# A change to a kernel

A Trainium2 kernel in Tile. Each change is traced through the code before it is run; then its result is given, and at the end why.

## The inputs

From the reference program:

~~~python
D_MODEL = 1024
BATCH = 1
SEQ = 512
DEPTH = 1
D_CONV = D_MODEL // 2
CONV_WIDTH = 31
GROUP_DIM = 64
N_HEADS = 8
N_KV_HEADS = 2
HEAD_DIM = 64
D_ATTN = N_HEADS * HEAD_DIM
D_KV = N_KV_HEADS * HEAD_DIM
WINDOW = 128
BLOCK = 128
D_IN = 2 * D_CONV + D_ATTN + 2 * D_KV
N_GROUPS = 4
EXPERTS_PER_GROUP = 8
N_EXPERTS = N_GROUPS * EXPERTS_PER_GROUP
TOP_K = 2
D_EXPERT = D_MODEL // 4
ALPHA = (2.0 * DEPTH) ** 0.25
BETA = (8.0 * DEPTH) ** -0.25
EPS = 1e-5
NEG_INF = -1e30
kernel_name = "hymba_conformer_swa_sink_hmoe_deepnorm_adaln"
_drawn_inputs = setup_inputs
def setup_inputs(seed: int = 0) -> dict:
    key = jax.random.key(seed)
    ks = jax.random.split(key, 32)
    L, D = DEPTH, D_MODEL
    nrm = lambda k, shp, s: jax.random.normal(k, shp, jnp.float32) * s
    col_scale = jnp.concatenate([
        jnp.full((2 * D_CONV,), BETA), jnp.ones((D_ATTN + D_KV,)), jnp.full((D_KV,), BETA)])
    return {
        "x": nrm(ks[0], (BATCH, SEQ, D), 1.0),
        "c": nrm(ks[1], (BATCH, D), 1.0),
        "w_ada": nrm(ks[2], (L, D, 6 * D), 0.5 * D ** -0.5),
        "b_ada": nrm(ks[3], (L, 6 * D), 0.02),
        "w_in": nrm(ks[4], (L, D, D_IN), D ** -0.5) * col_scale,
        "b_in": nrm(ks[5], (L, D_IN), 0.02),
        "conv_w": nrm(ks[6], (L, CONV_WIDTH, D_CONV), CONV_WIDTH ** -0.5),
        "conv_b": nrm(ks[7], (L, D_CONV), 0.02),
        "conv_ln_g": 1.0 + nrm(ks[8], (L, D_CONV), 0.02),
        "conv_ln_b": nrm(ks[9], (L, D_CONV), 0.02),
        "conv_out_g": 1.0 + nrm(ks[10], (L, D_CONV), 0.02),
        "sinks": nrm(ks[11], (L, N_HEADS), 0.5),
        "attn_out_g": 1.0 + nrm(ks[12], (L, D_ATTN), 0.02),
        "w_out": nrm(ks[13], (L, D_CONV + D_ATTN, D), (D_CONV + D_ATTN) ** -0.5 * BETA),
        "b_out": nrm(ks[14], (L, D), 0.02),
        "ln1_g": 1.0 + nrm(ks[15], (L, D), 0.02),
        "ln1_b": nrm(ks[16], (L, D), 0.02),
        "w_router_group": nrm(ks[17], (L, D, N_GROUPS), D ** -0.5),
        "b_router_group": nrm(ks[18], (L, N_GROUPS), 0.01),
        "w_router_expert": nrm(ks[19], (L, D, N_EXPERTS), D ** -0.5),
        "b_router_expert": nrm(ks[20], (L, N_EXPERTS), 0.01),
        "w_gate": nrm(ks[21], (L, N_EXPERTS, D, D_EXPERT), D ** -0.5 * BETA),
        "w_up": nrm(ks[22], (L, N_EXPERTS, D, D_EXPERT), D ** -0.5 * BETA),
        "w_down": nrm(ks[23], (L, N_EXPERTS, D_EXPERT, D), D_EXPERT ** -0.5 * BETA),
        "ln2_g": 1.0 + nrm(ks[24], (L, D), 0.02),
        "ln2_b": nrm(ks[25], (L, D), 0.02),
    }
def setup_inputs(seed=0):
    import zlib
    import numpy as np
    out = dict(_drawn_inputs(seed))
    spreads = {}
    factors = {'b_ada': 4.806,
     'b_in': 5.545,
     'conv_b': 7.882,
     'conv_ln_g': 8.0,
     'conv_ln_b': 8.0,
     'conv_out_g': 8.0,
     'sinks': 8.0,
     'attn_out_g': 8.0,
     'b_out': 8.0,
     'ln1_g': 2.848,
     'ln1_b': 2.85,
     'w_router_group': 4.556,
     'b_router_group': 8.0,
     'w_router_expert': 4.519,
     'b_router_expert': 8.0,
     'w_gate': 4.15,
     'w_up': 3.991,
     'w_down': 4.012,
     'ln2_g': 2.859,
     'ln2_b': 2.806}
    for name, (base, spread) in spreads.items():
        noise = np.random.default_rng([zlib.crc32(name.encode()), seed]).standard_normal(out[name].shape)
        drawn = base * np.exp(spread * noise) if base else spread * noise
        out[name] = __import__('jax').numpy.asarray(drawn.astype(out[name].dtype))
    for name, factor in factors.items():
        out[name] = (out[name] * factor).astype(out[name].dtype)
    return out
~~~

## The kernel

This version passes the check below. Parts that the changes do not touch are left out, as marked.

~~~python
from contextlib import ExitStack
import concourse.bass as bass
import concourse.tile as tile
from concourse import mybir
from concourse.masks import make_identity
from concourse._compat import with_exitstack
F32 = mybir.dt.float32
F32R = mybir.dt.float32r
BF = mybir.dt.bfloat16
I32 = mybir.dt.int32
U32 = mybir.dt.uint32
AF = mybir.ActivationFunctionType
# ... lines 13 to 15 left out
P = 128
SEQ = 512
D = 1024
NB = 4
KD = 8
NE = 32
FE = 256
DC = 512
TAPS = 31
ALPHA = 2.0 ** 0.25
# ... lines 26 to 29 left out
def hymba_block(ctx, tc, x, c, w_ada, b_ada, w_in, b_in, conv_w, conv_b, conv_ln_g, conv_ln_b,
# ... lines 31 to 37 left out
    def pool(name, bufs=1, **kw):
        return ctx.enter_context(tc.tile_pool(name=name, bufs=bufs, **kw))
    cst = pool("cst")
# ... lines 41 to 49 left out
    pc1 = p1.enter_context(tc.tile_pool(name="cst1", bufs=1, side="right"))
# ... lines 51 to 56 left out
    def pstp(name):
        return ps.tile([P, 512], F32, tag="tp", name=name, bufs=2)
    def w4(name, dt=F32):
        return pr.tile([P, D], dt, tag="w4", name=name, bufs=4)
# ... lines 61 to 64 left out
    V, S, T, G = nc.vector, nc.scalar, nc.tensor, nc.gpsimd
    class Ring:
# ... lines 67 to 77 left out
        def done(self, n=1):
            self.end += n
            self.pump()
# ... lines 81 to 85 left out
    xacc = cst.tile([P, NB, D], F32, name="xacc")
# ... lines 87 to 91 left out
    rows = {}
# ... lines 93 to 101 left out
        rows[key] = r
# ... lines 103 to 112 left out
        rows[key] = r
# ... lines 114 to 123 left out
    brb = pc1.tile([P, 40], F32, name="brb")
# ... lines 125 to 127 left out
    wr = pc1.tile([P, KD, 40], F32, name="wr")
# ... lines 129 to 131 left out
    l1g = cst.tile([P, KD], F32, name="l1g")
    later_load(l1g, ln1_g[0].rearrange("(p k) -> p k", k=KD))
    l1b = cst.tile([P, KD], F32, name="l1b")
# ... lines 135 to 171 left out
    ident = cst.tile([P, P], F32, name="ident")
# ... lines 173 to 181 left out
    on512 = pc1.tile([P, P], F32, name="on512")
# ... lines 183 to 185 left out
    triu = cst.tile([P, P], BF, name="triu")
    G.affine_select(out=triu, in_=onesb, pattern=[[1, P]], compare_op=ALU.is_gt, fill=0.0,
# ... lines 188 to 190 left out
    G.affine_select(out=maskf[:, 0:128], in_=maskf[:, 0:128], pattern=[[1, P]],
                    compare_op=ALU.is_gt, fill=BIGN, base=0, channel_multiplier=-1)
    G.affine_select(out=maskf[:, 128:256], in_=maskf[:, 128:256], pattern=[[-1, P]],
                    compare_op=ALU.is_ge, fill=BIGN, base=0, channel_multiplier=1)
    maskb = pc1.tile([P, 256], BF, name="maskb")
    G.tensor_copy(maskb, maskf)
    iota1 = cst.tile([P, 512], F32, name="iota1")
    G.iota(iota1, pattern=[[1, 512]], base=0, channel_multiplier=0, allow_small_or_imprecise_dtypes=True)
    iota0 = cst.tile([P, 32], F32, name="iota0")
    G.iota(iota0, pattern=[[1, 32]], base=0, channel_multiplier=0, allow_small_or_imprecise_dtypes=True)
    epst = cst.tile([P, 1], F32, name="epst")
    V.memset(epst, EPS)
    mhalf = cst.tile([P, 1], F32, name="mhalf")
    V.memset(mhalf, -0.5)
    s4 = cst.tile([P, NB, 2, 4], F32, name="s4")
    V.memset(s4, 1.0)
    for k in range(2):
        G.iota(s4[:, :, k, 0], pattern=[[P, NB]], base=1, channel_multiplier=1, allow_small_or_imprecise_dtypes=True)
    tp = pstp("tp_stc")
    T.transpose(tp[:, 0:24], stc, ident[0:24, 0:24])
# ... lines 211 to 213 left out
    S.activation(sil, colc[:, 0:KD], AF.Silu)
    crep = pc1.tile([P, KD, 32], F32, tag="crep", name="crep")
    V.tensor_copy(crep, sil[:, :, None].to_broadcast([P, KD, 32]))
    bsc1 = pc1.tile([P, KD], F32, name="bsc1")
    V.tensor_scalar(bsc1, colc[:, 16:24], 1.0, None, op0=ALU.add)
    col = pc1.tile([P, 64], F32, name="col")
    cw = pc1.tile([P, NB, 32], F32, name="cw")
# ... lines 221 to 223 left out
    def columns():
        tp = pstp("tp_stg")
        T.transpose(tp[:, 0:64], stg, ident[0:64, 0:64])
        V.tensor_copy(col, tp[:, 0:64])
        tp = pstp("tp_cw")
        for g in range(4):
            T.transpose(tp[:, g * 32:g * 32 + TAPS], cws[:, g * P:(g + 1) * P], ident[:TAPS, :TAPS])
        V.tensor_copy(cw[:, :, 0:TAPS], tp[:, :P].rearrange("p (g t) -> p g t", t=32)[:, :, 0:TAPS])
    xT = ph.tile([P, KD, SEQ], F32, tag="b16", name="xT", bufs=1)
    def x_t(k):
        tp = pstp("tp_x")
        for b in range(NB):
            T.transpose(tp[:, b * P:(b + 1) * P], xacc[:, b, k * P:(k + 1) * P], ident)
        (V.tensor_copy if k % 2 else S.copy)(xT[:, k, :], tp)
    def ada0(acc, a, i):
        t = ck["a0", a, i].rearrange("p (kk v n) -> p kk v n", kk=2, v=2)
# ... lines 240 to 244 left out
        RS.done()
    sh1 = pc1.tile([P, KD], F32, name="sh1")
    sc1 = pc1.tile([P, KD], F32, name="sc1")
    def finish0(acc, a):
        ms = k2("ms0")
        V.tensor_copy(ms, acc)
        pc = pstp("pc0")[:, 0:8]
# ... lines 252 to 254 left out
        ks = slice(4 * a, 4 * a + 4)
        V.tensor_add(sc1[:, ks], pv[:, 1, :], bsc1[:, ks])
        V.tensor_add(sh1[:, ks], pv[:, 0, :], colc[:, 8 + 4 * a:12 + 4 * a])
    hh = pi.tile([P, KD, SEQ], F32R, name="hh")
    hl = pi.tile([P, KD, SEQ], F32R, name="hl")
    def h_hi(k):
        S.activation(hh[:, k, :], xT[:, k, :], AF.Identity, bias=sh1[:, k:k + 1], scale=sc1[:, k:k + 1])
    def h_lo(k):
        V.tensor_scalar(xT[:, k, :], xT[:, k, :], sc1[:, k:k + 1], sh1[:, k:k + 1], op0=ALU.mult, op1=ALU.add)
# ... lines 264 to 267 left out
    vt = pm_.tile([P, NB, P], F32, name="vt")
# ... lines 269 to 275 left out
    def split(u, a):
# ... lines 277 to 280 left out
        for i, src in enumerate(srcs):
            cs = slice(i * w, (i + 1) * w)
            S.activation(hi[:, :, cs], src[:, 4 * a:4 * a + 4, :], AF.Copy)
            V.tensor_sub(lo[:, :, cs], src[:, 4 * a:4 * a + 4, :], hi[:, :, cs].bitcast(F32))
        return hi, lo
    def mm(acc, w, a):
        hi, lo = w
        for i, (l, r) in enumerate(((hi, hh), (lo, hh), (hi, hl))):
# ... lines 289 to 292 left out
    def conv_groups(gs):
        yps = {}
        def v(g, j):
            if j == 0:
                V.tensor_scalar(y[:, g, :], vp[:, g, 0:SEQ], cw[:, g, 0:1], C("cb", g), op0=ALU.mult, op1=ALU.add)
            else:
                V.scalar_tensor_tensor(y[:, g, :], vp[:, g, j:j + SEQ], cw[:, g, j:j + 1], y[:, g, :],
                                       op0=ALU.mult, op1=ALU.add)
        def p(g, j):
            if j == 1:
                yps[g] = pm_.tile([P, SEQ], F32, tag="yp", name="yp", bufs=2)
                S.activation(yps[g], vp[:, g, j:j + SEQ], AF.Copy, scale=cw[:, g, j:j + 1])
                return
            t = pm_.tile([P, SEQ], F32, tag="yt", name="yt", bufs=2)
            S.activation(t, vp[:, g, j:j + SEQ], AF.Copy, scale=cw[:, g, j:j + 1])
            G.tensor_tensor(yps[g], yps[g], t, op=ALU.add)
        def m(g):
            G.tensor_tensor(y[:, g, :], y[:, g, :], yps[g], op=ALU.add)
# ... lines 311 to 318 left out
    held = {}
    def post_ua(g, acc):
        held[g] = acc
    def post_ub(g, acc):
        sg = pm_.tile([P, 512], F32, tag="sg", name="sg", bufs=2)
        S.activation(sg, acc, AF.Sigmoid, bias=C("bu", 4 + g))
        V.scalar_tensor_tensor(vp[:, g, 30:], held[g], C("bu", g), sg, op0=ALU.add, op1=ALU.mult)
        if g % 2:
            conv_groups((g - 1, g))
        RW.done()
    def post_q(j, acc):
        S.activation(qT[:, j, :], acc, AF.Identity, bias=C("bq", j))
        if j == 3:
            RW.done(2)
    def post_k(acc):
        S.activation(kT, acc, AF.Identity, bias=C("bkv", 0))
    def post_v(acc):
        vT = pm_.tile([P, 512], F32, tag="sg", name="vT", bufs=2)
        S.activation(vT, acc, AF.Identity, bias=C("bkv", 1))
        tp = pstp("tp_v")
        for b in range(NB):
            T.transpose(tp[:, b * P:(b + 1) * P], vT[:, b * P:(b + 1) * P], ident)
        V.tensor_copy(vt.rearrange("p b c -> p (b c)"), tp)
        RW.done()
# ... lines 343 to 351 left out
    def later():
        for s in (1, 2):
            acc = psB(f"ada{s}")
            ms = bm[:, s - 1, :]
            for k in range(KD):
# ... lines 357 to 360 left out
                RS.done()
                yield
            V.tensor_add(ms, acc, ms)
            yield
            nc.sync.dma_start(modd[s - 1], ms[0:P:32, :])
            yield
    lat = later()
    def step(n):
        for _ in range(n):
            next(lat, None)
# ... lines 371 to 376 stand in the diff
    w, accs = {}, {}
    h_hi(0)
    h_hi(1)
    h_lo(0)
    w[0, 0] = split(0, 0)
    for k in (2, 3):
        h_hi(k)
# ... lines 384 to 408 left out
    for i, (u, a) in enumerate(half):
# ... lines 410 to 421 left out
    pr0 = rws.enter_context(tc.tile_pool(name="rows0", bufs=1, side="right", reuse_waits="tile"))
    row = {}
    att = ExitStack()
    pa_ = att.enter_context(tc.tile_pool(name="att", bufs=1, side="right", reuse_waits="tile"))
# ... lines 426 to 438 left out
    def exp_table():
        i = S.preload_act_table_set("natural_log_exp_and_others")
        tc.keep_in_program_order(i)
    def rstd(pm, nm, rt=None):
        if rt is None:
            rt = pa_.tile([P, 512], F32, tag="t2", name=nm, bufs=4)
        S.activation(rt, pm, AF.Ln, bias=epst)
        S.activation(rt, rt, AF.Exp, scale=-0.5)
# ... lines 447 to 450 left out
    def scores(b):
        k0 = 0 if b else 1
        keys = slice((b - 1 + k0) * P, (b + 1) * P)
        mb = maskb[:, None, k0 * P:].to_broadcast([P, 2, 256 - k0 * P])
# ... lines 455 to 466 left out
    def soft(b):
# ... lines 468 to 470 left out
        nm = pa_.tile([P, 8], F32, tag="nm", name="nm", bufs=2)
        es = pa_.tile([P, 8], F32, tag="es", name="es", bufs=2)
        rs = pa_.tile([P, 8], F32, tag="rs", name="rs", bufs=2)
        for h in range(2):
            hs = slice(4 * h, 4 * h + 4)
            for i in (2 * h, 2 * h + 1):
                V.tensor_reduce(nm[:, 2 * i:2 * i + 2], sp[i][:, :, k0 * P:], axis=AX.X, op=ALU.max)
            V.scalar_tensor_tensor(nm[:, hs], nm[:, hs], 0.125, sinkj[:, hs], op0=ALU.mult, op1=ALU.max)
            V.tensor_sub(es[:, hs], sinkj[:, hs], nm[:, hs])
            V.tensor_scalar(nm[:, hs], nm[:, hs], -1.0, None, op0=ALU.mult)
            for i in (2 * h, 2 * h + 1):
                for j in range(2):
                    q = 2 * i + j
                    S.activation(ex[:, i, j, k0 * P:], sp[i][:, j, k0 * P:], AF.Exp, bias=nm[:, q:q + 1],
                                 scale=0.125, accum_out=rs[:, q:q + 1])
            S.activation(es[:, hs], es[:, hs], AF.Exp)
        for h in range(2):
# ... lines 488 to 490 left out
            for i in (2 * h, 2 * h + 1):
                for j in range(2):
                    q = 2 * i + j
                    V.tensor_scalar(ex[:, i, j, k0 * P:], ex[:, i, j, k0 * P:], rs[:, q:q + 1], None, op0=ALU.mult)
        st_[b] = ex
    def values(b):
# ... lines 497 to 499 left out
        for kt in range(k0, 2):
            for s in range(2):
                tp = pstp("tp_p")
                for j in range(4):
                    T.transpose(tp[:, j * P:(j + 1) * P], ex[:, 2 * (j // 2) + s, j % 2, kt * P:(kt + 1) * P], ident)
                pT = pa_.tile([P, 512], F32, tag="pT", name="pT", bufs=4)
                (V.tensor_copy if s else S.copy)(pT, tp)
# ... lines 507 to 512 left out
        sq = pa_.tile([P, 512], F32, tag="t2", name="sqa", bufs=4) if b < NB - 1 else k2("sqa")
        S.activation(sq, po, AF.Square)
        st_[b] = po, sq
    def att_rms(b, rt=None):
        po, sq = st_[b]
        pm = pstp("pm")
        T.matmul(pm, bd, sq, start=True, stop=True)
        rt = rstd(pm, "rta", rt)
        for j in range(4):
            js = slice(j * P, (j + 1) * P)
            V.scalar_tensor_tensor(yA[:, j, b * P:(b + 1) * P], po[:, js], C("ag", j), rt[:, js],
                                   op0=ALU.mult, op1=ALU.mult)
    def conv_mean():
        pm = pstp("lnm")
        for g in range(4):
            T.matmul(pm, on512, y[:, g, :], start=g == 0, stop=g == 3)
        for g in range(4):
            V.tensor_sub(y[:, g, :], y[:, g, :], pm)
            S.activation(vp[:, g, 0:512], y[:, g, :], AF.Square)
    def conv_norm():
        pv = pstp("lnv")
        for g in range(4):
            T.matmul(pv, on512, vp[:, g, 0:512], start=g == 0, stop=g == 3)
# ... lines 536 to 538 left out
    def conv_silu():
        for g in range(4):
            tc.keep_in_program_order(S.activation(y[:, g, :], y[:, g, :], AF.Silu, bias=C("cbb", g), scale=C("cg", g)))
        exp_table()
        for g in range(4):
            S.activation(vp[:, g, 0:512], y[:, g, :], AF.Square)
    def conv_rms():
# ... lines 546 to 549 left out
        for g in range(4):
            rt = rstd(pms[g], "rtr")
            V.scalar_tensor_tensor(y[:, g, :], y[:, g, :], C("cog", g), rt, op0=ALU.mult, op1=ALU.mult)
# ... lines 553 to 582 left out
    values(3)
    att_rms(2)
    step(99)
    row["bo"] = pc1.tile([P, D], F32, tag="bm", name="rbo")
    nc.sync.dma_start(row["bo"], bcast(b_out[0], P))
    row["g1"] = pr0.tile([P, D], F32, tag="rw", name="rg1")
    nc.sync.dma_start(row["g1"], bcast(flat[0, 0:1024], P))
# ... lines 590 to 604 stand in the diff
    mid.close()
    att.close()
    ringB = pool("ringB", NRB, reuse_waits="tile")
    pr = rws.enter_context(tc.tile_pool(name="rows", bufs=1, side="right", reuse_waits="tile"))
    ctx.enter_context(tc.manual_schedule())
    seq = [ringW] * NRW + [ringS] * (NRS - 4) + [ringB] * NRB + [ringS] * 4
    NR = len(seq)
# ... lines 612 to 617 left out
    def load_gu(e, a):
        t = echunk(f"gu{e}_{a}").rearrange("p (m k f) -> p m k f", m=2, k=4)
        for m, w in enumerate((w_gate, w_up)):
# ... lines 621 to 625 left out
        W[e, 2] = t
    loads = []
    for q in range(8):
        for e in [8 * j + q for j in (range(4) if q else (3, 2, 1, 0))]:
            loads += [lambda e=e, a=a: load_gu(e, a) for a in range(2)] + [lambda e=e: load_dn(e)]
    def emit_loads(upto):
        while loads and nck[0] < upto:
# ... lines 633 to 663 stand in the diff
            sx[b, "st"] = small("st", 12)
            sx[b, "xh"] = pr.tile([P, D], F32, name=f"xh{b}")
        po = psA("po")
        for i, k in enumerate([4, 5, 6, 7, 0, 1, 2, 3]):
            if i in mids:
                mids[i]()
            T.matmul(po.rearrange("t (c k) -> t c k", k=4), y[:, k, b * P:(b + 1) * P], wo[k][:, :, 4 * hf:4 * hf + 4],
                     start=i == 0, stop=i == KD - 1)
        xv = sx[b, "xh"].rearrange("t (k p) -> t p k", p=P)[:, :, 4 * hf:4 * hf + 4]
        tv = xacc[:, b, :].rearrange("t (p k) -> t p k", k=KD)[:, :, 4 * hf:4 * hf + 4]
        V.tensor_tensor(xv, po.rearrange("t (c k) -> t c k", k=4), tv, op=ALU.add)
        V.bn_stats(sx[b, "st"][:, hf * 6:(hf + 1) * 6], sx[b, "xh"][:, hf * 512:(hf + 1) * 512])
    def moments(b):
        mv = small("mv", 2)
        V.bn_aggr(mv, sx[b, "st"])
        ve = small("ve", 1)
        V.tensor_scalar(ve, mv[:, 1:2], EPS, None, op0=ALU.add)
        rst = small(f"rst{b}", 1)
        G.tensor_tensor(rst, ve, mhalf, op=ALU.pow)
# ... lines 683 to 691 stand in the diff
        S.activation(xh, xh, AF.Identity, bias=sx[b, "n"][1], scale=sx[b, "n"][0])
        nc.sync.dma_start(xhd[b * P:(b + 1) * P, :], xh)
    def residual1(b):
        tv = xacc[:, b, :].rearrange("t (p k) -> t p k", k=KD)
        G.tensor_tensor(tv, sx[b, "xh"].rearrange("t (k p) -> t p k", p=P),
                        row["lg"].rearrange("t (p k) -> t p k", k=KD), op=ALU.mult)
    def transposed(b, hf):
        xh = sx[b, "xh"]
        if hf == 0:
            sx[b, "xhT"] = pr.tile([P, KD, P], F32, tag="xhT", name="xhT")
        tp = pstp("tp_h")
# ... lines 703 to 710 stand in the diff
        n = len(bs)
        b0 = bs[0]
        lg = small("lg", 40 * n).rearrange("p (b c) -> p b c", b=n)
        for i, b in enumerate(bs):
            V.scalar_tensor_tensor(lg[:, i, :], pls[:, b, :], sx[b, "n"][0], sx[b, "n"][2], op0=ALU.mult, op1=ALU.add)
        g8 = small("g8", 8 * n).rearrange("p (b c) -> p b c", b=n)
        gi = small("gi", 8 * n, U32).rearrange("p (b c) -> p b c", b=n)
        for i in range(n):
            V.max(out=g8[:, i, :], in_=lg[:, i, 0:8])
        for i in range(n):
            V.max_index(gi[:, i, :], g8[:, i, :], lg[:, i, 0:8])
        gf = small("gf", n)
        V.tensor_copy(gf, gi[:, :, 0])
        om = small("om", 4 * n).rearrange("p (b g) -> p b g", b=n)
        V.tensor_tensor(om, iota0[:, None, 0:4].to_broadcast([P, n, 4]), gf[:, :, None].to_broadcast([P, n, 4]),
                        op=ALU.not_equal)
        em = small("em", 32 * n).rearrange("p (b c) -> p b c", b=n)
        for i in range(n):
            V.scalar_tensor_tensor(em[:, i, :].rearrange("p (g e) -> p g e", g=4),
                                   om[:, i, :, None].to_broadcast([P, 4, 8]), BIGN,
                                   lg[:, i, 8:40].rearrange("p (g e) -> p g e", g=4), op0=ALU.mult, op1=ALU.add)
        e8 = small("e8", 8 * n).rearrange("p (b c) -> p b c", b=n)
        ei = small("ei", 8 * n, U32).rearrange("p (b c) -> p b c", b=n)
        for i in range(n):
            V.max(out=e8[:, i, :], in_=em[:, i, :])
        for i in range(n):
            V.max_index(ei[:, i, :], e8[:, i, :], em[:, i, :])
        ef = small("ef", 2 * n)
        V.tensor_copy(ef.rearrange("p (b k) -> p b k", b=n), ei[:, :, 0:2])
        E = Eall[:, 2 * b0:2 * (b0 + n), :]
        V.tensor_tensor(E, iota0[:, None, :].to_broadcast([P, 2 * n, 32]), ef[:, :, None].to_broadcast([P, 2 * n, 32]),
                        op=ALU.is_equal)
        Ev = E.rearrange("p (b k) e -> p b k e", k=2)
        V.tensor_add(Aall[:, b0:b0 + n, :], Ev[:, :, 0, :], Ev[:, :, 1, :])
# ... lines 745 to 752 stand in the diff
            for bb in range(b):
                T.matmul(prk[:, b, :], onesb, Aall[:, bb, :], start=False, stop=bb == b - 1, skip_group_check=True)
    def first_slots(bs):
        n = len(bs)
        b0 = bs[0]
        E = Eall[:, 2 * b0:2 * (b0 + n), :]
        Ev = E.rearrange("p (b k) e -> p b k e", k=2)
        rk = rkall[:, 2 * b0:2 * (b0 + n)]
        rt = k2("rt")[:, 0:64 * n].rearrange("p (b k e) -> p b k e", b=n, k=2)
        V.tensor_mul(rt, Ev, prk[:, b0:b0 + n, None, :].to_broadcast([P, n, 2, 32]))
        V.tensor_reduce(rk, rt.rearrange("p b k e -> p (b k) e"), axis=AX.X, op=ALU.add)
        R = R32[:, 2 * b0:2 * (b0 + n), :]
        V.tensor_tensor(R, iota0[:, None, :].to_broadcast([P, 2 * n, 32]), rk[:, :, None].to_broadcast([P, 2 * n, 32]),
                        op=ALU.is_equal)
        Lt = Ltok[:, 2 * b0:2 * (b0 + n), :]
        V.tensor_tensor(Lt, E, s4[:, b0:b0 + n, :, 0].rearrange("p b k -> p (b k)")[:, :, None]
                        .to_broadcast([P, 2 * n, 32]), op=ALU.mult)
    def slots0(bs):
        for b in bs:
            for k in range(2):
                c = 2 * b + k
                for j in range(4):
                    T.matmul(psl[j * 32:(j + 1) * 32, 0:8], R32[:, c, :], Ltok[:, c, 8 * j:8 * j + 8],
                             start=c == 0, stop=c == 7, tile_position=(0, j * 32), skip_group_check=True)
    def gates(bs):
        n = len(bs)
        b0 = bs[0]
        dd = rt_[b0]
        gs = small("gs", n)
        V.tensor_reduce(gs, dd[:, :, 0:4], axis=AX.X, op=ALU.add)
        es = small("es", n)
        V.tensor_reduce(es, dd[:, :, 4:6], axis=AX.X, op=ALU.add)
        V.tensor_mul(es, es, gs)
        V.reciprocal(es, es)
        w2 = small("w2", 2 * n).rearrange("p (b k) -> p b k", k=2)
        V.tensor_mul(w2, dd[:, :, 4:6], es[:, :, None].to_broadcast([P, n, 2]))
        V.tensor_copy(s4[:, b0:b0 + n, :, 1].bitcast(F32R), w2)
        V.tensor_sub(s4[:, b0:b0 + n, :, 2], w2, s4[:, b0:b0 + n, :, 1])
    def tables(b):
        L = pr.tile([P, 2, 4, 32], F32R, tag="L", name="L", bufs=2)
        Rs = [k2("R", F32R) for k in range(2)]
        for k in range(2):
            V.tensor_tensor(L[:, k], Eall[:, 2 * b + k, None, :].to_broadcast([P, 4, 32]),
                            s4[:, b, k, :, None].to_broadcast([P, 4, 32]), op=ALU.mult)
            V.tensor_scalar(Rs[k], iota1, rkall[:, 2 * b + k:2 * b + k + 1], None, op0=ALU.is_equal)
        def products():
            for k in range(2):
                c = 2 * b + k
                for j in range(4):
                    T.matmul(psl[j * 32:(j + 1) * 32, 8:24], R32[:, c, :], L[:, k, 1:3, 8 * j:8 * j + 8].bitcast(F32),
                             start=False, stop=c == 7, tile_position=(0, j * 32), skip_group_check=True)
                T.matmul(ptab, L[:, k].rearrange("p a e -> p (a e)"), Rs[k], start=c == 0, stop=c == 7,
                         skip_group_check=True)
        return products
    def first_rows(bs):
        n = len(bs)
        cs = slice(2 * bs[0], 2 * (bs[0] + n))
        if n > 2:
            first_rows(bs[:2])
            return first_rows(bs[2:])
        o2 = k2("o2")[:, 0:256 * n].rearrange("p (c j r) -> p c j r", j=4, r=32)
        V.tensor_tensor(o2, Eall[:, cs, :].rearrange("p c (j q) -> p c j q", q=8)[:, :, :, 0:1].to_broadcast([P, 2 * n, 4, 32]),
# ... lines 815 to 822 stand in the diff
    OH = rtt[:, 0:512].rearrange("p (b s) -> p b s", b=NB)
    Eall = rtt[:, 512:768].rearrange("p (c e) -> p c e", e=32)
# ... lines 825 to 832 stand in the diff
    psm = psB("psm")
    prk = psm[:, 0:128].rearrange("p (b e) -> p b e", b=NB)
# ... lines 835 to 867 stand in the diff
        src = xg0[k // 4][:, (k % 4) * P:(k % 4 + 1) * P]
        if k % 2:
            S.activation(xt0[:, k, :], src, AF.Identity, bias=Bc[:, k:k + 1], scale=Gc[:, k:k + 1])
        else:
# ... lines 872 to 878 stand in the diff
    V.tensor_copy(cnt, pcn)
    gu0 = psA("gu0")
    def gate_up0(ks):
        for k in ks:
            for j in range(4):
# ... lines 884 to 897 stand in the diff
    tk2 = cst.tile([P, 32], F32, name="tk2")
    gt2 = cst.tile([P, 32], F32, name="gt2")
    ixa = cst.tile([P, NS], F32, name="ixa")
    idx = cst.tile([P, NS], I32, name="idx")
# ... lines 902 to 909 stand in the diff
    mo = pool("mo", side="right", reuse_waits="tile")
    xgb, xgx = [], []
    for i in range(NX + 2):
        t = (mg if i < 4 else mo).tile([P, D], F32, name=f"xg{i}")
        (xgx if i else xgb).append(t)
    for t in xgb + xgx[:3]:
        G.memset(t, 0.0)
    def gather(slot, t, r=P):
        G.indirect_dma_start(out=t[0:r], out_offset=None, in_=xhd,
                             in_offset=bass.IndirectOffsetOnAxis(ap=idx[0:r, slot:slot + 1], axis=0),
                             bounds_check=SEQ - 1, oob_is_err=False)
# ... lines 921 to 948 stand in the diff
        nc.sync.dma_start(dbg["tk"], tk)
        nc.sync.dma_start(dbg["gt"], gt)
        nc.sync.dma_start(dbg["cnt"], cnt)
    ps1.close()
    pe = pool("pe", space=bass.MemoryType.PSUM, reuse_waits="tile")
    def psR(name):
        return pe.tile([P, 512], F32, tag="r", name=name, bufs=7)
    g2r = mo.tile([P, D], F32, name="g2r")
    nc.sync.dma_start(g2r, bcast(flat[1, 1024:2048], P))
    l1br = tmp[:, 2:4, :].rearrange("p a n -> p (a n)")
    nc.sync.dma_start(l1br, bcast(ln1_b[0], P))
    emit_loads(NR)
    sel2 = mo.tile([P, 64], F32, name="sel2")
    V.tensor_add(sel2, ident[:, 0:64], ident[:, 64:128])
    def to_xt(xg, nm="x", n=P):
        xt = xt0 if nm == "b" else mo.tile([P, KD, P], F32, name="xt" + nm)[:, :, 0:n]
        for hf in range(2):
            tp = psR("tp_g")
            for q in range(4):
                T.transpose(tp[:, q * n:(q + 1) * n], xg[0:n, (4 * hf + q) * P:(4 * hf + q + 1) * P], ident[0:n, 0:n])
            for q in range(4):
                k = 4 * hf + q
                if q < XTA:
                    S.activation(xt[:, k, :], tp[:, q * n:(q + 1) * n], AF.Identity, bias=Bc[:, k:k + 1],
                                 scale=Gc[:, k:k + 1])
                else:
                    V.tensor_scalar(xt[:, k, :], tp[:, q * n:(q + 1) * n], Gc[:, k:k + 1], Bc[:, k:k + 1],
                                    op0=ALU.mult, op1=ALU.add)
        return xt
    def one_hot(tcol):
        oh = mo.tile([P, SEQ], F32R, tag="oh", name="oh", bufs=NOH)
        V.tensor_scalar(oh, iota1, 1.0, tcol, op0=ALU.add, op1=ALU.is_equal)
        return oh
    def fold(e, eng=G):
        eng.tensor_tensor(W[e, 2], W[e, 2], g2r[:, None, :].to_broadcast([P, 2, D]), op=ALU.mult)
    def scaled(pys, gate, g2=False):
        ys = []
        for n in range(2):
            yh = mo.tile([P, 512], F32R, tag="yh", name="yh", bufs=2)
            yl = mo.tile([P, 512], F32R, tag="yl", name="yl", bufs=2)
            if g2:
                t = tmp[:, n, :]
                V.scalar_tensor_tensor(t, pys[n], gate, g2r[:, n * 512:(n + 1) * 512], op0=ALU.mult, op1=ALU.mult)
                S.copy(yh, t)
                V.tensor_sub(yl, t, yh.bitcast(F32))
            else:
                S.activation(yh, pys[n], AF.Copy, scale=gate)
                V.scalar_tensor_tensor(yl, pys[n], gate, yh.bitcast(F32), op0=ALU.mult, op1=ALU.subtract)
            ys.append((yh, yl))
        return ys
    def add(pc, b, n):
        fs = slice(n * 512, (n + 1) * 512)
        V.tensor_add(xacc[:, b, fs], xacc[:, b, fs], pc)
    def combine(oh, ys):
        for n in range(2):
            pcs = [psR("pc") for b in range(NB)]
            for i in range(2):
                for b, pc in enumerate(pcs):
                    T.matmul(pc, oh[:, b * P:(b + 1) * P], ys[n][i], start=i == 0, stop=i == 1)
            for b, pc in enumerate(pcs):
                add(pc, b, n)
    def extra(slot, e, xt):
        at = mo.tile([P, 2, P], F32, tag="at", name="at", bufs=1)
        oh = one_hot(tk[:, slot:slot + 1])
        def a_t(a, k):
            tp = psR("tp_a")
            T.transpose(tp[:, 0:P], a, ident)
            V.tensor_copy(at[:, k, :], tp[:, 0:P])
        gus = [psR("gu0"), psR("gu1")]
        for h in range(2):
            for k in range(KD):
                T.matmul(gus[h][:, 0:FE], xt[:, k, :], W[e, k // 4][:, :, k % 4, h * P:(h + 1) * P],
# ... lines 1021 to 1023 left out
            a = mo.tile([P, P], F32, tag="a", name="a", bufs=2)
            S.activation(a, gus[h][:, 0:P], AF.Silu)
            V.tensor_mul(a, a, gus[h][:, P:FE])
# ... lines 1027 to 1032 left out
        combine(oh, scaled(pys, gt[:, slot:slot + 1], e % 8 in (0, 7)))
    def extra64(e, xt):
        at = mo.tile([P, 2, P], F32, tag="at", name="at", bufs=1)
        oh = one_hot(tk2[:, e:e + 1])
        def part(h):
            gp = psR("gp2")
            for k in range(4):
                for i in range(2):
                    T.matmul(gp[i * 64:(i + 1) * 64, 0:FE], xt[:, 2 * k + i, :],
                             W[e, k // 2][:, :, (2 * k + i) % 4, h * P:(h + 1) * P],
                             start=k == 0, stop=k == 3, tile_position=(0, i * 64))
            gs = mo.tile([P, FE], F32, tag="gs2", name="gs2", bufs=2)
            S.copy(gs, gp[:, 0:FE])
            return gs
        def act(h, gs):
# ... lines 1048 to 1050 left out
            a = mo.tile([P, P], F32, tag="a", name="a", bufs=2)[:, 0:64]
            S.activation(a, ag[:, 0:64], AF.Silu)
# ... lines 1053 to 1062 left out
        combine(oh, scaled(pys, gt2[:, e:e + 1], e % 8 in (0, 7)))
# ... lines 1064 to 1081 left out
        bufs = [xgx[j], xgx[NX]]
# ... lines 1083 to 1103 left out
    def base(q, xt):
        es = [8 * j + q for j in range(4)]
        last = q == 7
        gu = pe.tile([P, 512], F32, name="gub") if q else gu0
        def gate_up(ks, js):
            for k in ks:
                for j in js:
                    T.matmul(gu[j * 32:(j + 1) * 32, :], xt[:, k, j * 32:(j + 1) * 32], W[es[j], k // 4][:, :, k % 4, :],
# ... lines 1112 to 1120 left out
        elif last:
            gate_up(range(KD), range(3))
            more(q, 3, ns[q][3])
            for b in range(NB):
                V.scalar_tensor_tensor(xacc[:, b, :], l1br, ALPHA, xacc[:, b, :], op0=ALU.mult, op1=ALU.add)
            gate_up(range(KD), [3])
            oh = one_hot(tk[:, q:q + 1])
        else:
            oh = one_hot(tk[:, q:q + 1])
# ... lines 1130 to 1138 stand in the diff
                fetch(0, j)
            gather(1, xgb[0])
            for j in (3, 2, 1):
                more(0, j, ns[0][j])
            oh = one_hot(tk[:, q:q + 1])
            nxt = None
        elif last:
# ... lines 1146 to 1148 left out
        at = mo.tile([P, 2, P], F32, name="atb")
        tp = psR("tp_a")
        for k in range(2):
            T.transpose(tp[:, k * P:(k + 1) * P], a[:, k * P:(k + 1) * P], ident)
# ... lines 1153 to 1157 left out
        return nxt, oh, scaled(pys, gt[:, q:q + 1], q in (0, 7))
    def residual(b, n):
        pc = psR("pc")
        T.matmul(pc, ident, xacc[:, b, n * 512:(n + 1) * 512], start=True, stop=False, skip_group_check=True)
# ... lines 1162 to 1179 left out
    for i, src in enumerate((ln2_g[0], ln2_b[0])):
        nc.sync.dma_start(rows2[:, i, :], bcast(src, P))
    def f_small(nm, n):
        return mo.tile([P, n], F32, tag=nm, name=nm, bufs=2)
    def f_add(b):
        G.tensor_tensor(xacc[:, b, :], xacc[:, b, :], rows2[:, 1, :], op=ALU.add)
        nc.sync.dma_start(out[b * P:(b + 1) * P, :], xacc[:, b, :])
    pcs = xt
    for b in range(NB):
        if b >= len(pcs):
            pcs.append([residual(b, n) for n in range(2)])
        st = f_small("stf", 12)
        for n in range(2):
# ... lines 1193 to 1195 left out
            V.bn_stats(st[:, n * 6:(n + 1) * 6], pc)
        mv = f_small("mvf", 2)
        V.bn_aggr(mv, st)
        ve = f_small("vef", 1)
        V.tensor_scalar(ve, mv[:, 1:2], EPS, None, op0=ALU.add)
        rst = f_small("rstf", 1)
        G.tensor_tensor(rst, ve, mhalf, op=ALU.pow)
        if b:
            f_add(b - 1)
        t = xacc[:, b, :]
        for n in range(2):
            fs = slice(n * 512, (n + 1) * 512)
            V.scalar_tensor_tensor(t[:, fs], pcs[b][n], mv[:, 0:1], rows2[:, 0, fs], op0=ALU.subtract, op1=ALU.mult)
        if b < NB - 1:
            S.activation(t, t, AF.Copy, scale=rst)
        else:
            V.scalar_tensor_tensor(t[:, 0:512], t[:, 0:512], rst, rows2[:, 1, 0:512], op0=ALU.mult, op1=ALU.add)
            S.activation(t[:, 512:D], t[:, 512:D], AF.Copy, scale=rst)
            G.tensor_tensor(t[:, 512:D], t[:, 512:D], rows2[:, 1, 512:D], op=ALU.add)
# ... lines 1215 to 1231 left out
def kernel(**inputs):
# ... lines 1233 to 1241 left out
    for i, (shape, dtype) in enumerate(_OUTS):
# ... lines 1243 to 1248 left out
~~~

## The check

Each version is built for the chip and then run in the instruction-level simulator with its race detector on. The run must end, and the outputs must be finite and agree with the reference within bounds. A version can fail by a data race, a semaphore race, a deadlock, NaN or inf, wrong values, a read of memory that it has not written, or a refusal by the build. The simulator fills memory that was never written with NaN and refuses most reads of bytes that still belong to an earlier tile. Tile gives a tile its slot at its first write; tiles of one tag take their slots in the order in which the code first writes them, while other ready work may be reordered; a deadlock over slots is found when the kernel is built.

## Change 1, to the kernel above

~~~diff
--- before.py
+++ after.py
@@ -371,6 +371,8 @@
     accA, accB = psB("ada0a"), psB("ada0b")
     for k in range(KD):
         x_t(k)
+    for b in range(NB):
+        G.tensor_scalar(xacc[:, b, :], xacc[:, b, :], ALPHA, None, op0=ALU.mult)
     for i in range(4):
         ada0(accA, 0, i)
     finish0(accA, 0)
@@ -590,15 +592,34 @@
     for o in range(4):
         t = ck["wo", o].rearrange("p (k n) -> p k n", k=2)
         G.tensor_tensor(t, t, row["g1"][:, None, :].to_broadcast([P, 2, D]), op=ALU.mult)
-    V.tensor_mul(row["bo"], row["bo"], row["g1"])
+    G.tensor_tensor(row["bo"], row["bo"], row["g1"], op=ALU.mult)
     for b in range(NB):
-        V.scalar_tensor_tensor(xacc[:, b, :], xacc[:, b, :], ALPHA, row["bo"], op0=ALU.mult, op1=ALU.add)
+        G.tensor_tensor(xacc[:, b, :], xacc[:, b, :], row["bo"], op=ALU.add)
     row["lg"] = pr0.tile([P, D], F32, tag="rw", name="rlg")
     nc.sync.dma_start(row["lg"], bcast(ln1_g[0], P))
+    S.activation(row["lg"], row["lg"], AF.Copy, scale=ALPHA)
     sh2 = cst.tile([P, KD], F32, name="sh2")
     sc2 = cst.tile([P, KD], F32, name="sc2")
     nc.sync.dma_start(sh2, flat[0, 1024:2048].rearrange("(p k) -> p k", k=KD))
     nc.sync.dma_start(sc2, flat[1, 0:1024].rearrange("(p k) -> p k", k=KD))
+    Gc = cst.tile([P, KD], F32, name="Gc")
+    Bc = cst.tile([P, KD], F32, name="Bc")
+    csb = cst.tile([P, 40], F32, name="csb")
+    V.tensor_scalar(sc2, sc2, 1.0, None, op0=ALU.add)
+    V.tensor_mul(Gc, l1g, sc2)
+    V.tensor_mul(Bc, l1b, sc2)
+    V.tensor_add(Bc, Bc, sh2)
+    pl = pstp("tp_rb")
+    for i, c_ in enumerate((Bc, Gc)):
+        for k in range(KD):
+            T.matmul(pl[0:1, i * 40:(i + 1) * 40], c_[:, k:k + 1], wr[:, k, :], start=k == 0, stop=k == KD - 1)
+    rw2 = cst.tile([1, 80], F32, name="rw2")
+    V.tensor_scalar(rw2, pl[0:1, 0:80], float(DC), None, op0=ALU.mult)
+    pl = pstp("tp_rc")
+    T.matmul(pl[:, 0:80], on512[0:1, :], rw2, start=True, stop=True)
+    V.tensor_add(brb, brb, pl[:, 0:40])
+    V.tensor_copy(csb, pl[:, 40:80])
+    V.tensor_mul(wr, wr, Gc[:, :, None].to_broadcast([P, KD, 40]))
     wo = [ck["wo", i // 2][:, (i % 2) * D:(i % 2 + 1) * D].rearrange("p (c k) -> p c k", k=KD) for i in range(KD)]
     if "yc" in dbg:
         nc.sync.dma_start(dbg["yc"], y)
@@ -633,31 +654,9 @@
             loads.pop(0)()
     emit_loads(NR - 4)
     xhd = dram.tile([SEQ, D], F32, name="xhd")
-    Gc = cst.tile([P, KD], F32, name="Gc")
-    Bc = cst.tile([P, KD], F32, name="Bc")
     Aall = cst.tile([P, NB, 32], BF, name="Aall")
     def small(nm, n, dt=F32):
         return pr.tile([P, n], dt, tag=f"s_{nm}{n}", name=nm, bufs=2 if nm in ("mv", "ve", "rst", "nmr", "st") else 1)
-    def router_columns():
-        V.tensor_scalar(sc2, sc2, 1.0, None, op0=ALU.add)
-        V.tensor_mul(Gc, l1g, sc2)
-        V.tensor_mul(Bc, l1b, sc2)
-        V.tensor_add(Bc, Bc, sh2)
-        Bb = pr.tile([P, KD, P], F32, tag="xhT", name="Bb")
-        V.tensor_copy(Bb, Bc[:, :, None].to_broadcast([P, KD, P]))
-        return Bb
-    csb = small("csb", 40)
-    def router_weights(Bb):
-        pl = pstp("tp_rb")
-        for k in range(KD):
-            T.matmul(pl[:, 0:40], Bb[:, k, :], wr[:, k, :], start=k == 0, stop=k == KD - 1)
-        V.tensor_add(brb, brb, pl[:, 0:40])
-        V.tensor_mul(wr, wr, Gc[:, :, None].to_broadcast([P, KD, 40]))
-    def router_sums():
-        pl = pstp("tp_rc")
-        for k in range(KD):
-            T.matmul(pl[:, 0:40], on512, wr[:, k, :], start=k == 0, stop=k == KD - 1)
-        V.tensor_copy(csb, pl[:, 0:40])
     sx = {}
     def oproj(b, hf, mids={}):
         if hf == 0:
@@ -683,9 +682,7 @@
         nmr = small("nmr", 1)
         V.scalar_tensor_tensor(nmr, mv[:, 0:1], -1.0, rst, op0=ALU.mult, op1=ALU.mult)
         lgb = small(f"lgb{b}", 40)
-        nm5 = small("nm5", 1)
-        V.tensor_scalar(nm5, nmr, float(DC), None, op0=ALU.mult)
-        V.scalar_tensor_tensor(lgb, csb, nm5, brb, op0=ALU.mult, op1=ALU.add)
+        V.scalar_tensor_tensor(lgb, csb, nmr, brb, op0=ALU.mult, op1=ALU.add)
         sx[b, "n"] = rst, nmr, lgb
     def normal(b):
         xh = sx[b, "xh"]
@@ -703,8 +700,8 @@
         for q in range(4):
             T.transpose(tp[:, q * P:(q + 1) * P], xh[:, (4 * hf + q) * P:(4 * hf + q + 1) * P], ident)
         S.copy(sx[b, "xhT"][:, 4 * hf:4 * hf + 4, :].rearrange("p k t -> p (k t)"), tp)
-    def logits(b):
-        for k in range(KD):
+    def logits(b, ks=range(KD)):
+        for k in ks:
             T.matmul(pls[:, b, :], sx[b, "xhT"][:, k, :], wr[:, k, :], start=k == 0, stop=k == KD - 1)
     rt_ = {}
     def choose(bs):
@@ -745,8 +742,9 @@
         dd = small("dd", 6 * n).rearrange("p (b c) -> p b c", b=n)
         V.tensor_sub(dd[:, :, 0:4], lg[:, :, 0:4], g8[:, :, 0:1].to_broadcast([P, n, 4]))
         V.tensor_sub(dd[:, :, 4:6], e8[:, :, 0:2], e8[:, :, 0:1].to_broadcast([P, n, 2]))
-        S.activation(dd, dd, AF.Exp)
         rt_[b0] = dd
+    def exps(b):
+        S.activation(rt_[b], rt_[b], AF.Exp)
     def rank(bs):
         for b in bs:
             T.matmul(prk[:, b, :], triu, Aall[:, b, :], start=True, stop=b == 0, skip_group_check=True)
@@ -815,8 +813,8 @@
                         R32[:, cs, None, :].to_broadcast([P, 2 * n, 4, 32]), op=ALU.mult)
         ov = o2.rearrange("p (b k) j r -> p b k (j r)", k=2)
         V.tensor_add(OH[:, bs[0]:bs[0] + n, :], ov[:, :, 0, :], ov[:, :, 1, :])
-    def gather0(b):
-        for k in range(KD):
+    def gather0(b, ks=range(KD)):
+        for k in ks:
             T.matmul(xg0[k // 4][:, (k % 4) * P:(k % 4 + 1) * P], sx[b, "xh"][:, k * P:(k + 1) * P], OH[:, b, :],
                      start=b == 0 and k % 4 == 0, stop=b == NB - 1, skip_group_check=True)
     rtt = pc1.tile([P, D], F32, tag="bm", name="rtt")
@@ -825,8 +823,6 @@
     R32 = rtt[:, 768:1024].rearrange("p (c e) -> p c e", e=32)
     Ltok = pc1.tile([P, KD, 32], F32, tag="crep", name="Ltok")
     rkall = pr.tile([P, 2 * NB], F32, name="rkall")
-    Bb = router_columns()
-    S.activation(row["lg"], row["lg"], AF.Copy, scale=ALPHA)
     oproj(0, 0)
     att_rms(3, k2("rta"))
     ptab = psB("ptab")
@@ -835,33 +831,39 @@
     pcn = psm[:, 128:160]
     pls = psm[:, 192:352].rearrange("p (b c) -> p b c", b=NB)
     psl = psA("psl")[:, 0:32]
-    router_weights(Bb)
-    oproj(0, 1, {4: lambda: (router_sums(), transposed(0, 0))})
+    oproj(0, 1, {4: lambda: transposed(0, 0)})
     moments(0)
-    early = [0, 1, 2]
+    done = {}
+    def tabs(b):
+        if b >= 0:
+            slots0([b])
+            done[b]()
     for b in range(1, NB):
+        if b > 1:
+            gates([b - 2])
+            done[b - 2] = tables(b - 2)
         oproj(b, 0, {3: lambda: transposed(b - 1, 1), 6: lambda: (logits(b - 1), normal(b - 1), residual1(b - 1))})
-        if b < NB - 1:
-            oproj(b, 1, {4: lambda: transposed(b, 0)})
-        else:
-            choose(early)
-            oproj(b, 1, {4: lambda: transposed(b, 0), 6: lambda: (rank(early), first_slots(early), first_rows(early))})
+        choose([b - 1])
+        exps(b - 1)
+        oproj(b, 1, {1: lambda: tabs(b - 2), 4: lambda: transposed(b, 0), 6: lambda: (
+            rank([b - 1]), first_slots([b - 1]), first_rows([b - 1]), logits(b, range(4)) if b == NB - 1 else None)})
         moments(b)
     xg0 = [psA("xg0"), psA("xg1")]
-    gather0(0)
+    gather0(0, range(4))
     transposed(3, 1)
+    gather0(0, range(4, KD))
+    logits(3, range(4, KD))
+    normal(3)
+    choose([3])
     gather0(1)
-    logits(3)
-    choose([3])
-    normal(3)
-    gates(early)
-    done = [tables(0)]
     gather0(2)
     rank([3])
-    slots0(early)
-    done[0]()
+    exps(3)
+    S.preload_act_table_set("silu_and_others")
     first_slots([3])
     first_rows([3])
+    gates([2])
+    done[2] = tables(2)
     gather0(3)
     xt0 = cst.tile([P, KD, P], F32, name="xt0")
     for k in range(KD):
@@ -872,7 +874,6 @@
             V.tensor_scalar(xt0[:, k, :], src, Gc[:, k:k + 1], Bc[:, k:k + 1], op0=ALU.mult, op1=ALU.add)
     emit_loads(NR - 3)
     residual1(3)
-    slots0([3])
     for b in range(NB):
         T.matmul(pcn, onesb, Aall[:, b, :], start=b == 0, stop=b == NB - 1, skip_group_check=True)
     cnt = cst.tile([P, 32], I32, name="cnt")
@@ -884,14 +885,11 @@
                 T.matmul(gu0[j * 32:(j + 1) * 32, :], xt0[:, k, j * 32:(j + 1) * 32], W[8 * j, k // 4][:, :, k % 4, :],
                          start=k == 0, stop=k == KD - 1, tile_position=(0, j * 32))
     gate_up0(range(4))
-    done = tables(1)
-    done()
+    tabs(2)
     gates([3])
-    done = tables(2)
-    done()
-    done = tables(3)
+    done[3] = tables(3)
     gate_up0(range(4, KD))
-    done()
+    tabs(3)
     NS = 8 + 4 * 32
     tk = cst.tile([P, NS], F32, name="tk")
     gt = cst.tile([P, NS], F32, name="gt")
@@ -902,8 +900,6 @@
     def index(c0, c1):
         V.tensor_scalar(ixa[:, c0:c1], tk[:, c0:c1], 0.0, NOSLOT, op0=ALU.is_equal, op1=ALU.mult)
         V.scalar_tensor_tensor(idx[:, c0:c1], tk[:, c0:c1], -1.0, ixa[:, c0:c1], op0=ALU.add, op1=ALU.add)
-    V.tensor_copy(tk[:, 0:8], psl[:, 0:8])
-    index(0, 8)
     rws.close()
     p1.close()
     mg = pool("mg", side="right", reuse_waits="tile")
@@ -921,28 +917,32 @@
     for t in xgx[3:]:
         G.memset(t, 0.0)
     tmp = mo.tile([P, 4, 512], F32, name="gs")
+    a0 = mo.tile([P, FE], F32, tag="ab", name="ab")
+    S.activation(a0, gu0[:, 0:FE], AF.Silu)
     tab = tmp[:, 0:2, :].rearrange("p a n -> p (a n)")[:, 0:544]
     V.memset(tab[:, 512:544], 0.0)
     V.tensor_copy(tab[:, 0:512], ptab)
-    bsl = tmp[:, 2, 0:16]
-    V.tensor_copy(bsl, psl[:, 8:24])
-    V.tensor_add(gt[:, 0:8], bsl[:, 0:8], bsl[:, 8:16])
-    tb2 = tmp[:, 1, 128:256]
-    V.tensor_copy(tb2.rearrange("p (r c) -> p r c", r=2), tab[:, None, 32:96].to_broadcast([P, 2, 64]))
-    ps2 = pstp("tp_s2")[:, 0:P]
-    T.transpose(ps2, tb2, ident)
-    x2 = tmp[:, 1, 256:352]
-    V.tensor_copy(x2, ps2[:, 0:96])
-    V.tensor_copy(tk2, x2[:, 0:32])
-    V.tensor_add(gt2, x2[:, 32:64], x2[:, 64:96])
+    V.tensor_mul(a0, a0, gu0[:, FE:2 * FE])
     psx = pstp("tp_sx")
     for j in range(4):
         T.transpose(psx[:, j * P:(j + 1) * P], tab[:, 32 + j * P:32 + (j + 1) * P], ident)
     V.tensor_copy(tmp[:, 3, :], psx)
     xsl = tmp[:, 3, :].rearrange("p (j a e) -> p j a e", j=4, a=4)
     V.tensor_copy(tk[:, 8:NS].rearrange("p (j e) -> p j e", j=4), xsl[:, :, 0, :])
-    index(8, NS)
+    V.tensor_copy(tk[:, 0:8], psl[:, 0:8])
+    index(0, NS)
+    tb2 = tmp[:, 1, 128:256]
+    V.tensor_copy(tb2.rearrange("p (r c) -> p r c", r=2), tab[:, None, 32:96].to_broadcast([P, 2, 64]))
+    ps2 = pstp("tp_s2")[:, 0:P]
+    T.transpose(ps2, tb2, ident)
+    bsl = tmp[:, 2, 0:16]
+    V.tensor_copy(bsl, psl[:, 8:24])
+    V.tensor_add(gt[:, 0:8], bsl[:, 0:8], bsl[:, 8:16])
     V.tensor_add(gt[:, 8:NS].rearrange("p (j e) -> p j e", j=4), xsl[:, :, 1, :], xsl[:, :, 2, :])
+    x2 = tmp[:, 1, 256:352]
+    V.tensor_copy(x2, ps2[:, 0:96])
+    V.tensor_copy(tk2, x2[:, 0:32])
+    V.tensor_add(gt2, x2[:, 32:64], x2[:, 64:96])
     if "xhd" in dbg:
         nc.sync.dma_start(dbg["xhd"], xhd)
         nc.sync.dma_start(dbg["x1d"].rearrange("(b p) n -> p b n", p=P), xacc)
@@ -1130,9 +1130,10 @@
             gate_up(range(4), range(4))
             counts(q + 1)
             gate_up(range(4, KD), range(4))
-        a = mo.tile([P, FE], F32, name="ab")
-        S.activation(a, gu[:, 0:FE], AF.Silu)
-        V.tensor_mul(a, a, gu[:, FE:2 * FE])
+        a = mo.tile([P, FE], F32, tag="ab", name="ab") if q else a0
+        if q:
+            S.activation(a, gu[:, 0:FE], AF.Silu)
+            V.tensor_mul(a, a, gu[:, FE:2 * FE])
         if q == 0:
             counts(0)
             for j in (3, 2, 1, 0):
~~~

### Trace

1. The hunks in order.
 - After `x_t`: GpSimd scales `xacc[:, b, :]` by ALPHA for four blocks.
 - Row block: the `row["bo"]` product and the `xacc` add move to GpSimd, and the `lg` scale moves up. `Gc`, `Bc`, `csb`, `rw2` go into `cst`. Two `tp` PSUM tiles carry the router row sums; `brb` and `wr` are updated.
 - `router_columns`, `router_weights`, `router_sums`, `Bb` and `nm5` go away.
 - `logits` and `gather0` take `ks`; `exps(b)` is split from `choose`.
 - Main loop: `choose`, `rank`, `first_slots`, `first_rows`, `gates`, `tables`, `tabs` run per block, so `small` tags are made with n=1.
 - Tail: `silu` preload, tables order, `a0` in `mo` tag `ab`, `tk`/`idx`/`gt` reordered, `a` in `base` becomes `a0` at q=0.

2. Does the early ALPHA scale spoil the transposes? `x_t(k)` reads `xacc[:, b, k*P:...]` for all k before the four GpSimd writes in code, and Tile orders a write after earlier readers. Later, `xacc = ALPHA*x + bo*g1` results from the plain add, the same value as the removed `scalar_tensor_tensor`. The GpSimd operands are all SBUF, which is legal for it. This closes.

3. Router algebra. For i=0 (Bc), eight matmuls have M=1 and N=40 into `pl[0:1, 0:40]`; for i=1 (Gc) they go into columns 40:80 of the same bank. The second `start` clears the bank's bits but not its data, as the Trainium skill's PSUM page states, and the first group has already ended at k=7. So the first 40 columns survive.
 `rw2 = 512*pl`; then `on512[0:1, :]` (K=1) spreads it. The old code used `on512` as a mean over `float(DC)` and undid it with `nm5 = nmr*512`, so the entries are 1/512 and the result is `pl` itself.
 Old: `lgb = (sum/512)*(512*nmr) + brb`. New: `csb*nmr + brb`. They are equal. `wr` is multiplied by `Gc` after both groups read it. Each Vector op has at most one PSUM input. `l1g` and `l1b` come from `later_load`, whose issue lies in lines left out. No value fault appears.

4. PSUM bank `psm` holds `prk`, `pcn` and `pls`. Could a split group of `logits` be cut by a `start`? At b=3, mid 6 runs `rank([2])`, `first_slots([2])`, `first_rows([2])`, then `logits(3, range(4))`. Afterwards come `gather0(0, range(4))` into `xg0`, transposes into `tp`, `gather0(0, 4..7)`, and `logits(3, range(4, KD))`. No `start=True` falls into `psm` between; `rank([3])` follows `choose([3])`. The first half needs only k=0..3 of `xhT`, written by `transposed(3, 0)` at mid 4. This closes.

5. Bank `psl`: the first matmul per quadrant j is c=0 from `slots0([0])` with `start`, inside `tabs(0)` at b=2. Products use `start=False` on columns 8:24, where bits are clear, so they overwrite and then add. Order: tabs(0) at b=2, tabs(1) at b=3, tabs(2) and tabs(3) in the tail, so c runs 0..7. The mids lambda is called inside its own `oproj`, so `b` is current. This closes.

6. `xh` order at the tail: `transposed(3, 1)` reads the unnormalised `xh3`, then `normal(3)` overwrites it, and `gather0(3)` reads it later. This closes.

7. `small` tags with n=1. The rule is `bufs=2 if nm in ("mv", "ve", "rst", "nmr", "st") else 1`, with tag `s_{nm}{n}`. Before, `choose(early)` had n=3, hence `dd` tag `s_dd18`, and `choose([3])` had `s_dd6`: two separate slots. Now every `dd` has tag `s_dd6` with one slot. Which `dd` tiles outlive their `choose`? All do: `rt_[b0] = dd`, read by `exps(b)` and `gates([b])`. By hand:
 - b=1: `choose([0])` writes dd0; `exps(0)`.
 - b=2: `gates([0])` is the last reader of dd0; then `choose([1])` writes dd1.
 - b=3: `gates([1])` is the last reader of dd1; then `choose([2])` writes dd2; `exps(2)`.
 - Tail: `choose([3])` writes dd3, then `gather0(1)`, `gather0(2)`, `rank([3])`, `exps(3)`, preload, `first_slots([3])`, `first_rows([3])`, and only then `gates([2])`.
 The loop visits close, but the tail does not: dd2 is still to be read by `V.tensor_reduce(gs, dd[:, :, 0:4], ...)` and the two later reads in `gates([2])`.

8. Consequence. dd3's first write is `V.tensor_sub(dd[:, :, 0:4], lg[:, :, 0:4], ...)` on VectorE. It needs the only slot of `s_dd6`, freed when all accessors of dd2 are done. Those include the VectorE reads of `gates([2])`, later in code on the same engine.
 Could the scheduler put `gates([2])` first? Its inputs are ready after `exps(2)`, and it does not depend on dd3, so a free reordering could. But `ctx.enter_context(tc.manual_schedule())` was entered before this section. Earlier code pins order with `tc.keep_in_program_order`, while the new `S.preload_act_table_set("silu_and_others")` here carries no such pin, which fits a region issued in code order. In that code order a stalled `tensor_sub` blocks the `gates([2])` behind it. That is a cycle: dd3 waits for dd2's release, which waits for an instruction behind dd3's write.

9. The other one-slot names. `lg`, `g8`, `gi`, `gf`, `om`, `em`, `e8`, `ei`, `ef` end within their `choose`. `gs`, `es`, `w2` end within `gates`. `lgb{b}` and `rst{b}` are distinct per block; `nmr` of block b is last read by `normal(b)` before `moments(b+1)`. Only `dd` is held too long.

10. `tables`: `L` has two slots and each is drained by its `tabs` before two more are made: tables(2), tabs(2), tables(3), tabs(3). The R tiles from `k2` are used by the same `tabs`; k2's slot count is left out, but no other printed `k2` tile is made between `tables(2)` and `tabs(2)`. No fault appears.

11. Tail. `a0` is written from `gu0` after `gate_up0` has finished all eight k and before `ps1.close()`. At q=1 the tag `ab` slot waits for the q=0 transposes, earlier in code. `index(0, NS)` follows writes of `tk[:, 0:8]` and `tk[:, 8:NS]`, covering all 136 columns. `tb2`, `bsl`, `x2` and `tmp[:, 3]` occupy disjoint parts of `tmp`; `tab` ends at column 544, that is `tmp[:, 1, 32]`, before 128. The `gt` sums read `bsl` and `xsl`, both written. This closes.

12. Weighing. Arithmetic, banks and the tail order all close. One fault remains: `choose([3])` needs the sole `s_dd6` slot while `gates([2])`, later on VectorE, still has to read dd2. In code order this is a certain slot cycle, to be found at the build. The residual doubt is whether the scheduler may lift `gates([2])` past the blocked write. The forecast is a deadlock.

Verdict before the run: it deadlocks (chance of passing: 14 in 100).

### Result

The version deadlocked.

~~~text
DeadlockException: Deadlock detected!
Tile dd_2165 (needed by I-2166, InstTensorTensor from kernel.py::743) is waiting for a slot of tag 's_dd6' of pool 'rows' (bufs=1); all of that tag's slots are held by dd_2058.
If the tiles on a line above must be live at the same time, raise bufs= for their tag or give some of them another tag.
  line 1246, in kernel: with tile.TileContext(nc, **TCK) as tc:
~~~

## Why change 1 failed

Another version passed the same check. Against the failing version:

~~~diff
--- before.py
+++ after.py
@@ -656,7 +656,7 @@
     xhd = dram.tile([SEQ, D], F32, name="xhd")
     Aall = cst.tile([P, NB, 32], BF, name="Aall")
     def small(nm, n, dt=F32):
-        return pr.tile([P, n], dt, tag=f"s_{nm}{n}", name=nm, bufs=2 if nm in ("mv", "ve", "rst", "nmr", "st") else 1)
+        return pr.tile([P, n], dt, tag=f"s_{nm}{n}", name=nm, bufs=2 if nm in ("mv", "ve", "nmr", "st", "dd") else 1)
     sx = {}
     def oproj(b, hf, mids={}):
         if hf == 0:
~~~

The code decides it: `small` keys its tag on name and width, `tag=f"s_{nm}{n}"`, and gives `dd` one slot. With `choose` now called one block at a time, each `dd` is `small("dd", 6 * n)` with n=1, so all four share `s_dd6`. Each stays live from `choose` until its reads in `gates`, through `rt_[b0] = dd`.

In the loop, `gates([b - 2])` stands before `choose([b - 1])`, so blocks 0 and 1 release the slot in time. The tail runs `choose([3])` well before `gates([2])`. The fourth `dd` therefore needs the slot at its first write, `V.tensor_sub(dd[:, :, 0:4], ...)`, while the third is held by reads still to come. The message reports this: `dd_2165` waits, and all slots "are held by dd_2058" (likely blocks 3 and 2).

In the earlier passing kernel `choose([3])` also preceded `gates(early)`, but `early` had n=3. Its tile had tag `s_dd18`, apart from `s_dd6`.

The repair puts "dd" in the `bufs=2` list. At most two `dd` tiles are then live: `gates([0])` and `gates([1])` stand before `choose([2])`, so when block 3's `dd` is first written only block 2's is still held, and the other slot is free. This cures the cycle. Dropping "rst" from the list is inert, because the name passed is `rst{b}`, which never matched.

On a chip. The build stops while the instructions are being ordered, so no program exists and nothing reaches a chip.

The trace in hindsight. Step 7 found the tag shared by four tiles and the tail order; step 8 turned it into the slot cycle. The message confirms tag, slot count and the first write, an `InstTensorTensor`.

Step 9 is false in one detail: it puts `nmr` under "The other one-slot names", yet `nmr` is in the `bufs=2` list. Its conclusion stands.

Step 8 rested partly on inference: that `manual_schedule()` keeps code order, read from a missing `keep_in_program_order`. The result settles its doubt, since `gates([2])` was not lifted ahead. Step 3 left the issue of `later_load`, and step 10 the slot count of `k2`, to left-out lines; the passing version, which differs in only one line, closes both for the check.

To carry over. When a batched call is split into per-block calls and tags carry the width, recompute each tag and count how many tiles of it are live between first write and last read, in the tail as well as the loop.
